# Eight-slot value-row ring for the gathered half, with a two-slot v_raw, in-place gate weights and a reordered tail

A Trainium2 kernel in raw Bass, reviewed for correctness before it was run.

## The reference

~~~python
import jax, jax.numpy as jnp
from jax import lax
import numpy as np
D_MODEL = 1024
BATCH = 1
SEQ = 1024
DEPTH = 1
ATTN_HEADS = 8
KV_HEADS = 2
HEAD_DIM = 64
ATTN_WIDTH = ATTN_HEADS * HEAD_DIM
KV_WIDTH = KV_HEADS * HEAD_DIM
CONV_CHANNELS = D_MODEL - ATTN_WIDTH
MIX_WIDTH = ATTN_WIDTH + CONV_CHANNELS
IN_WIDTH = ATTN_WIDTH + 2 * KV_WIDTH + 2 * CONV_CHANNELS
CONV_KERNEL = 31
WINDOW = 128
BLOCK = 128
ROPE_THETA = 10000.0
PEER_HEADS = 8
N_KEYS = 128
N_EXPERTS = N_KEYS * N_KEYS
PEER_QDIM = 256
PEER_TOPK = 16
PEER_BLOCK = 128
EPS = 1e-6
NEG = -1e30
kernel_name = "hymba_conformer_swa_peer_block"
def rms_norm(x, g):
    xf = x.astype(jnp.float32)
    y = xf * lax.rsqrt(jnp.mean(xf * xf, axis=-1, keepdims=True) + EPS)
    return (y * g.astype(jnp.float32)).astype(x.dtype)
def layer_norm(x, g, b):
    xf = x.astype(jnp.float32)
    mu = jnp.mean(xf, axis=-1, keepdims=True)
    xc = xf - mu
    y = xc * lax.rsqrt(jnp.mean(xc * xc, axis=-1, keepdims=True) + EPS)
    return (y * g.astype(jnp.float32) + b.astype(jnp.float32)).astype(x.dtype)
def rope(x, pos):
    half = x.shape[-1] // 2
    inv = ROPE_THETA ** (-jnp.arange(half, dtype=jnp.float32) / half)
    ang = pos.astype(jnp.float32)[:, None] * inv[None, :]
    cos = jnp.cos(ang)[None, :, None, :]
    sin = jnp.sin(ang)[None, :, None, :]
    xf = x.astype(jnp.float32)
    x1, x2 = xf[..., :half], xf[..., half:]
    return jnp.concatenate([x1 * cos - x2 * sin, x2 * cos + x1 * sin], axis=-1).astype(x.dtype)
def sliding_window_attention(q, k, v, sinks):
    B, S, H, d = q.shape
    nb = S // BLOCK
    G = H // KV_HEADS
    qb = q.reshape(B, nb, BLOCK, KV_HEADS, G, d)
    kb = k.reshape(B, nb, BLOCK, KV_HEADS, d)
    vb = v.reshape(B, nb, BLOCK, KV_HEADS, d)
    pad = ((0, 0), (1, 0), (0, 0), (0, 0), (0, 0))
    kcat = jnp.concatenate([jnp.pad(kb, pad)[:, :-1], kb], axis=2)
    vcat = jnp.concatenate([jnp.pad(vb, pad)[:, :-1], vb], axis=2)
    s = jnp.einsum('bnqhgd,bnkhd->bnhgqk', qb, kcat).astype(jnp.float32) * (d ** -0.5)
    qi = jnp.arange(BLOCK)[:, None]
    kj = jnp.arange(2 * BLOCK)[None, :]
    rel = qi + BLOCK - kj
    band = (rel >= 0) & (rel < WINDOW)
    exists = (jnp.arange(nb)[:, None, None] > 0) | (kj[None] >= BLOCK)
    mask = band[None] & exists
    s = jnp.where(mask[None, :, None, None], s, NEG)
    sink = sinks.astype(jnp.float32).reshape(KV_HEADS, G)[None, None, :, :, None, None]
    m = jnp.maximum(jnp.max(s, axis=-1, keepdims=True), sink)
    p = jnp.exp(s - m)
    p = p / (jnp.sum(p, axis=-1, keepdims=True) + jnp.exp(sink - m))
    o = jnp.einsum('bnhgqk,bnkhd->bnqhgd', p.astype(v.dtype), vcat)
    return o.reshape(B, S, H * d)
def conformer_conv(a, b, conv_w, conv_b, ln_g, ln_b):
    C = a.shape[-1]
    u = a * jax.nn.sigmoid(b)
    up = jnp.pad(u, ((0, 0), (CONV_KERNEL - 1, 0), (0, 0)))
    y = lax.conv_general_dilated(up, conv_w[:, None, :].astype(u.dtype), window_strides=(1,),
                                 padding='VALID', dimension_numbers=('NWC', 'WIO', 'NWC'),
                                 feature_group_count=C) + conv_b
    return jax.nn.silu(layer_norm(y, ln_g, ln_b))
def peer_ffn(x, w_q, sub_keys, u_tab, v_tab):
    B, S, D = x.shape
    xt = x.reshape(-1, PEER_BLOCK, D)
    def block(xb):
        T = xb.shape[0]
        q = (xb @ w_q).reshape(T, PEER_HEADS, 2, PEER_QDIM // 2)
        s = jnp.einsum('thpc,hpkc->thpk', q, sub_keys).astype(jnp.float32)
        top_s, top_i = lax.top_k(s, PEER_TOPK)
        cand = top_s[:, :, 0, :, None] + top_s[:, :, 1, None, :]
        best_s, best_c = lax.top_k(cand.reshape(T, PEER_HEADS, PEER_TOPK * PEER_TOPK), PEER_TOPK)
        i1 = jnp.take_along_axis(top_i[:, :, 0], best_c // PEER_TOPK, axis=-1)
        i2 = jnp.take_along_axis(top_i[:, :, 1], best_c % PEER_TOPK, axis=-1)
        ids = i1 * N_KEYS + i2
        g = jax.nn.softmax(best_s, axis=-1)
        ue = u_tab[ids]
        ve = v_tab[ids]
        act = jax.nn.gelu(jnp.einsum('td,thkd->thk', xb, ue).astype(jnp.float32), approximate=False)
        w = (g * act).astype(xb.dtype)
        return jnp.einsum('thk,thkd->td', w, ve)
    return lax.map(block, xt).reshape(B, S, D)
def setup_inputs(seed: int = 0) -> dict:
    key = jax.random.key(seed)
    ks = jax.random.split(key, 20)
    f32 = jnp.float32
    L = DEPTH
    def gain(k, n):
        return (1.0 + 0.02 * jax.random.normal(k, (L, n), f32))
    return {
        "x": jax.random.normal(ks[0], (BATCH, SEQ, D_MODEL), f32),
        "norm_mix_g": gain(ks[1], D_MODEL),
        "w_in": jax.random.normal(ks[2], (L, D_MODEL, IN_WIDTH), f32) * D_MODEL ** -0.5,
        "conv_w": jax.random.normal(ks[3], (L, CONV_KERNEL, CONV_CHANNELS), f32) * CONV_KERNEL ** -0.5,
        "conv_b": 0.02 * jax.random.normal(ks[4], (L, CONV_CHANNELS), f32),
        "conv_ln_g": gain(ks[5], CONV_CHANNELS),
        "conv_ln_b": 0.02 * jax.random.normal(ks[6], (L, CONV_CHANNELS), f32),
        "attn_sinks": 0.5 * jax.random.normal(ks[7], (L, ATTN_HEADS), f32),
        "attn_out_g": gain(ks[8], ATTN_WIDTH),
        "conv_out_g": gain(ks[9], CONV_CHANNELS),
        "w_out": jax.random.normal(ks[10], (L, MIX_WIDTH, D_MODEL), f32) * (0.5 * MIX_WIDTH ** -0.5),
        "norm_ffn_g": gain(ks[11], D_MODEL),
        "peer_w_q": jax.random.normal(ks[12], (L, D_MODEL, PEER_HEADS * PEER_QDIM), f32) * D_MODEL ** -0.5,
        "peer_sub_keys": jax.random.normal(ks[13], (L, PEER_HEADS, 2, N_KEYS, PEER_QDIM // 2), f32) * (PEER_QDIM // 2) ** -0.5,
        "peer_u": jax.random.normal(ks[14], (L, N_EXPERTS, D_MODEL), f32) * D_MODEL ** -0.5,
        "peer_v": jax.random.normal(ks[15], (L, N_EXPERTS, D_MODEL), f32) * 0.5,
        "final_norm_g": (1.0 + 0.02 * jax.random.normal(ks[16], (D_MODEL,), f32)),
    }
def reference(x, norm_mix_g, w_in, conv_w, conv_b, conv_ln_g, conv_ln_b, attn_sinks,
              attn_out_g, conv_out_g, w_out, norm_ffn_g, peer_w_q, peer_sub_keys,
              peer_u, peer_v, final_norm_g):
    B, S, _ = x.shape
    pos = jnp.arange(S, dtype=jnp.int32)
    splits = [ATTN_WIDTH, ATTN_WIDTH + KV_WIDTH, ATTN_WIDTH + 2 * KV_WIDTH,
              ATTN_WIDTH + 2 * KV_WIDTH + CONV_CHANNELS]
    h = x
    for l in range(DEPTH):
        hn = rms_norm(h, norm_mix_g[l])
        proj = hn @ w_in[l]
        q, k, v, ga, gb = jnp.split(proj, splits, axis=-1)
        q = rope(q.reshape(B, S, ATTN_HEADS, HEAD_DIM), pos)
        k = rope(k.reshape(B, S, KV_HEADS, HEAD_DIM), pos)
        v = v.reshape(B, S, KV_HEADS, HEAD_DIM)
        attn = sliding_window_attention(q, k, v, attn_sinks[l])
        conv = conformer_conv(ga, gb, conv_w[l], conv_b[l], conv_ln_g[l], conv_ln_b[l])
        mixed = jnp.concatenate([rms_norm(attn, attn_out_g[l]), rms_norm(conv, conv_out_g[l])], axis=-1)
        h = h + mixed @ w_out[l]
        hn = rms_norm(h, norm_ffn_g[l])
        h = h + peer_ffn(hn, peer_w_q[l], peer_sub_keys[l], peer_u[l], peer_v[l])
    return rms_norm(h, final_norm_g)
_drawn_inputs = setup_inputs
def setup_inputs(seed=0):
    import zlib
    import numpy as np
    out = dict(_drawn_inputs(seed))
    spreads = {}
    factors = {'conv_ln_b': 2.792,
     'attn_sinks': 8.0,
     'attn_out_g': 2.986,
     'conv_out_g': 2.864,
     'final_norm_g': 2.86}
    for name, (base, spread) in spreads.items():
        noise = np.random.default_rng([zlib.crc32(name.encode()), seed]).standard_normal(out[name].shape)
        drawn = base * np.exp(spread * noise) if base else spread * noise
        out[name] = __import__('jax').numpy.asarray(drawn.astype(out[name].dtype))
    for name, factor in factors.items():
        out[name] = (out[name] * factor).astype(out[name].dtype)
    return out
~~~

## The kernel before

This version passed the check below.

Parts that the change does not touch are left out, as marked.

~~~python
from contextlib import ExitStack
import concourse.bass as bass
from concourse import mybir
P = 128
D = 1024
T = 1024
DK = D // P
NT = T // P
HEADS, KVH, HD = 8, 2, 64
GQ = HEADS // KVH
CONV = 512
CC = CONV // P
TAPS = 31
PH = 8
HP = 2 * PH
NKEY = 128
TOPK = 16
EPS = 1e-6
NEG = -1e30
LOWEST = -3.0e38
HALF = T // 2
HT = HALF // P
SUB = 32
HOT = 8
HQ = HOT // 4
BLOCKS = P // HOT
RAW = 4
ROWS = 2
ROWS_CREDIT = ROWS * HQ
BANKS = 4
WIDE = 4
NCAND = WIDE * TOPK + (TOPK - WIDE) * WIDE
STEPS_PICK = 14
PICK_STEPS = 4
PICKED = list(range(NT // 2, NT)) + list(range(NT // 2))
TURN_AT = [STEPS_PICK * (i + 1) // (2 * PICK_STEPS) for i in range(NT // 2)]
GC = 4
NG = NKEY // GC
NB = NKEY // 4
WIDTH = 4 * P
KH = DK // 2
PITCH = NKEY * P
HOT_FROM = NB
HOTS = 2
VS = 4
PER_GROUP = P // (NG // HT)
CH_GATE = (0, 2, 10, 12)
CH_K, CH_V, CH_Q = 4, 5, 6
NCH = 14
NCH_ALONE = 12
LAST_C = CC - 1
CONV_STEP = 9
CONV_TAPS = 5
C_ID, C_ONE, C_IOTA, C_ROT, C_MASK0, C_MASK, C_COS, C_SIN = 0, 128, 256, 384, 512, 768, 1024, 2048
C_END = 3072
G_MIX, G_FFN, G_ATT, G_CONV, B_CONV, LN_G, LN_B, SINK, CW = 0, 8, 16, 20, 24, 28, 32, 36, 44
G_EPS = CW + CC * TAPS
G_PI = G_EPS + 1
G_END = G_PI + 1
# ... lines 60 to 63 left out
ALU = mybir.AluOpType
ACT = mybir.ActivationFunctionType
AX = mybir.AxisListType
def decoder_block(nc, x, xT, w_in, w_out, w_q, keysT, uT, uX, v_tab, consts, params, final_g, out):
    gates = nc.dram_tensor("gates", (NG, P, HALF // SUB, GC, SUB), F32, kind="Internal").ap()
    hidden = nc.dram_tensor("hidden", (HALF, PITCH), F32, kind="Internal").ap()
    hidden_items = hidden.rearrange("t (e o) -> (t e) o", o=1)
    h_rows = nc.dram_tensor("h_rows", (P, NT, D), F32, kind="Internal").ap()
# ... lines 72 to 74 left out
    def sb(name, shape, dt=F32, where=ctx):
        return where.enter_context(nc.sbuf_tensor(name, shape, dt))
    def at(offset, name, shape, dt=F32):
        with ExitStack() as there:
            if offset:
                there.enter_context(nc.sbuf_tensor(f"below_{name}", [P, offset // 4], F32))
            return there.enter_context(nc.sbuf_tensor(name, shape, dt))
    def sem(name):
        return ctx.enter_context(nc.semaphore(name))
    with ctx:
# ... lines 85 to 109 left out
        HN, MID = 32768, 65536
# ... lines 111 to 121 left out
        xraw = at(HN, "xraw", [P, 2, KH, WIDTH])
        hst = at(HN + 16384, "hst", [P, HT, WIDTH])
        hx = [at(HN + 24576, "hx0", [P, KH, WIDTH], F32R), at(MID + 8192, "hx1", [P, KH, WIDTH], F32R)]
        lx = [at(MID + 82400, "lx0", [P, KH, WIDTH], F32R), at(MID + 123360, "lx1", [P, KH, WIDTH], F32R)]
        gA = at(MID, "gA", [P, HT, P])
        hsel = at(MID + 2048, "hsel", [P, HT, P])
        selI = at(MID + 4096, "selI", [P, HT, BLOCKS, 2, HOT], BF16)
        selG = at(MID + 6144, "selG", [P, HT, P])
        cand = at(MID + 16384, "cand", [P, PH, NCAND])
# ... lines 131 to 134 left out
        bdigf = bdig[:, :, :].bitcast(F32)
        ranks = at(MID + 27136, "ranks", [P, 2, PH * TOPK], BF16)
        den = at(MID + 27648, "den", [P, 2, PH])
        idsA = at(MID + 36864, "idsA", [P, HT, P], U32)
        idsE = at(MID + 38912, "idsE", [P, HT, P], U32)
        picks = at(MID + 131552, "picks", [P, 2, PH, TOPK // 2, TOPK, 2], BF16)
        sel3 = at(MID + 139744, "sel3", [P, 3, P])
        idf = at(MID + 2048, "idf", [P, P])
        gbuf = [at(MID + 16384, "gbuf0", [P, NKEY, SUB]), at(16384, "gbuf1", [P, NKEY, SUB])]
        marks = [at(offset, f"marks{k}", [P, RAW // 2, 2, HOT // 2, NKEY, 2], BF16)
                 for k, offset in enumerate((MID + 131552, MID + 74208))]
        hot = at(0, "hot", [P, ROWS, 2, HOT, P])
        wA = at(MID + 4096, "wA", [P, HT, P])
        vring = at(HN + 8192, "vring", [P, VS, D])
        u_raw = at(HN, "u_raw", [P, 2, D])
        uh = at(HN + 24576, "uh", [P, 2, DK, P], F32R)
        ul = at(MID + 131552, "ul", [P, 2, DK, P], F32R)
        v_raw = at(MID + 8192, "v_raw", [P, GC, D])
        wh = at(MID + 24576, "wh", [P, GC, HALF], F32R)
        hg = at(MID + 32768, "hg", [P, 2, HALF])
        vh = at(MID + 40960, "vh", [P, GC, D], F32R)
        vl = at(MID + 57344, "vl", [P, GC, D], F32R)
        gt = at(MID + 74208, "gt", [P, HALF // SUB, GC, SUB])
        wl = at(MID + 82400, "wl", [P, GC, HALF], F32R)
        fg = at(MID + 123360, "fg", [P, D])
        fjunk = at(MID + 127456, "fjunk", [P, D])
        ps = ctx.enter_context(nc.psum_tensor("ps", [P, 8, 512], F32))
        def candidate_sums(i):
            st = s16[:, i, :, :].rearrange("p (h s) k -> p h s k", s=2)
            return [(cand[:, :, a0 * TOPK:a0 * TOPK + na * nb].rearrange("p h (a b) -> p h a b", a=na),
                     st[:, :, 0, a0:a0 + na].unsqueeze(3).to_broadcast([P, PH, na, nb]),
                     st[:, :, 1, 0:nb].unsqueeze(2).to_broadcast([P, PH, na, nb]))
                    for a0, na, nb in ((0, WIDE, TOPK), (WIDE, TOPK - WIDE, WIDE))]
        def flat(t):
            return t[:, :, :].rearrange("p n k -> p (n k)")
        def bank2(b):
            return ps[:, b:b + 2, :].rearrange("p b n -> p (b n)")
        consts_in, rope_in, params_in = sem("consts_in"), sem("rope_in"), sem("params_in")
# ... lines 173 to 213 left out
        STEPS = [(n, g) for n in range(NT) for g in range(KVH)]
        NS = len(STEPS)
        PART_STEPS = 9
# ... lines 217 to 219 left out
        def _(sp):
# ... lines 221 to 227 left out
            for c in range(4, NCH):
                sp.wait_ge(proj_ready, c - 3)
                sp.dma_start(wbuf[:, c % 4, :, :], w_in[c]).then_inc(w_in_slot[c % 4], 16)
            sp.dma_start(acc[:, 0:HT, :], x[0:HALF, :].rearrange("(n p) d -> p n d", p=P)).then_inc(x_in[0], 16)
            sp.wait_ge(part_ready, 4)
            sp.dma_start(wide[:, :, :], w_out).then_inc(wout_in, 16)
            sp.wait_ge(ao_t, NT)
            sp.dma_start(acc[:, HT:NT, :], x[HALF:T, :].rearrange("(n p) d -> p n d", p=P)).then_inc(x_in[1], 16)
            def load_wq(m):
                if m >= 2:
# ... lines 238 to 250 left out
            def write_gates(m):
                sp.wait_ge(gp_free, (m + 1) * (SUB // 4) + BANKS)
                sp.dma_start(gates[:, :, m, :, :].rearrange("g p c t -> p g (c t)"),
                             gbuf[m % 2][:, :, :].rearrange("p (g c) t -> p g (c t)", c=GC)).then_inc(gates_out[m % 2], 16)
            load_wq(0)
            load_wq(1)
# ... lines 257 to 275 left out
            for b in range(2):
                sp.wait_ge(gates_out[b], 16 * (HALF // SUB // 2))
            sp.wait_ge(gp_ready, HT * BLOCKS * HQ + ROWS_CREDIT)
            def load_rows(half):
                sp.dma_start(acc[:, half * HT:(half + 1) * HT, :],
                             h_rows[:, half * HT:(half + 1) * HT, :]).then_inc(rows_in[half], 16)
            def load_gates(g):
                sp.dma_start(gt[:, :, :, :], gates[g]).then_inc(g_in, 16)
            def load_group(g, first=False):
                for c in range(GC):
                    n = g * GC + c
                    if not first or c >= 2:
                        sp.wait_ge(uh_ready, n - 1)
                        sp.wait_ge(ul_ready, n - 1)
                        sp.dma_start(u_raw[:, c % 2, :], uT[g * GC + c]).then_inc(u_in[c % 2], 16)
                    if not first:
                        sp.wait_ge(vh_ready, n - GC + 1)
                        sp.wait_ge(vl_ready, n - GC + 1)
                    sp.dma_start(v_raw[:, c, :], v_tab[g * GC + c]).then_inc(v_in[c], 16)
                    if first and c == 0:
                        load_gates(g)
                if not first:
                    sp.wait_ge(w_ready, g * GC)
                    load_gates(g)
            sp.wait_ge(h1_ready, NB * HT)
            load_group(0, first=True)
            load_rows(1)
            load_rows(0)
            sp.dma_start(fg[:, :], final_g.partition_broadcast(P)).then_inc(fg_in, 16)
            with sp.Fori(1, NG) as g:
                load_group(g)
            for n in range(NT):
# ... lines 308 to 311 left out
        def _(pool):
            nc.gpsimd.memset(ubuf[:, :, 0:TAPS - 1], 0.0)
            nc.gpsimd.memset(kT[:, 0:P], 0.0)
            nc.gpsimd.memset(vv[:, 0, :], 0.0).then_inc(pads_ready, 1)
            pool.wait_ge(pads_ready, 1)
            for c in (0, 2):
                u, y = ubuf[:, c, TAPS - 1:], hnT[:, 4 + c, :]
                pool.wait_ge(gate_out, 2 * c + 2)
                nc.gpsimd.tensor_tensor(u, u, y, ALU.mult)
                pool.drain()
# ... lines 322 to 330 left out
            for m in range(HP):
                pool.wait_ge(wqh_ready, m + 1)
                nc.gpsimd.tensor_tensor(wql[:, m % 2, :, :], wqbuf[:, m % 2, :, :], wqh[:, m % 2, :, :].bitcast(F32),
                                        ALU.subtract).then_inc(wql_ready, 1)
            pool.sem_inc(hot_scaled, RAW)
            for n in range(HT * BLOCKS):
                i, b = divmod(n, BLOCKS)
                pool.wait_ge(hot_eq, n + 1)
                pool.wait_ge(gp_ready, (n + 1) * HQ)
                gate = selG[:, i, b * HOT:(b + 1) * HOT].rearrange("p (c e) -> p c e", e=2)
                nc.gpsimd.tensor_tensor(hot[:, b % ROWS, 1, :, :].rearrange("p (c e) k -> p c e k", e=2),
                                        marks[b % RAW // 2][:, b % 2, 1, :, :, :].rearrange("p c k e -> p c e k"),
                                        gate.unsqueeze(3).to_broadcast([P, HOT // 2, 2, NKEY]),
                                        ALU.mult).then_inc(hot_scaled, 1)
            def gather_value(c, j):
                if c and j == 0:
                    pool.wait_ge(act_ready, c)
                n, k = divmod(c * PER_GROUP + j, P)
                nc.gpsimd.indirect_dma_start(
                    out=hsel[:, n, k:k + 1], out_offset=None, in_=hidden_items,
                    in_offset=bass.IndirectOffsetOnAxis(ap=idsE[:, n, k:k + 1], axis=0)).then_inc(el_in, 16)
            def gather_values(c):
                for j in range(PER_GROUP):
                    gather_value(c, j)
            def gather_row(q):
                if q >= VS:
                    pool.wait_ge(cb_done, q - VS + 1)
                n, k = divmod(q, P)
                nc.gpsimd.indirect_dma_start(
                    out=vring[:, q % VS, :], out_offset=None, in_=v_rows,
                    in_offset=bass.IndirectOffsetOnAxis(ap=idsA[:, n, k:k + 1], axis=0)).then_inc(v_got[q % VS], 16)
            pool.wait_ge(ids_ready, HT)
            for n in range(HT):
                pool.wait_ge(hst_out[n], 16 * NB)
            gather_values(0)
            gather_values(1)
            pool.wait_ge(lx_ready, 2 * NB)
            for c in range(NG):
                for j in range(PER_GROUP + VS):
                    if j < PER_GROUP:
                        gather_row(c * PER_GROUP + j)
                    if j >= VS and c + 2 < NG:
                        gather_value(c + 2, j - VS)
        @block.scalar
        def _(act):
            for k in range(DK):
                act.wait_ge(xT_in[k], 16)
                if k >= 2:
                    act.wait_ge(sq_used, k - 1)
                nc.scalar.activation(tmp[:, k % 2, :], wide[:, k, :], ACT.Square).then_inc(sq_ready, 1)
            act.wait_ge(sq_used, DK)
            act.wait_ge(params_in, 16)
            nc.scalar.activation(rb[:, :], bank2(0), ACT.Sqrt, bias=par[:, G_EPS:G_PI], scale=1.0 / D).then_inc(rms_root, 1)
            def copy_raw(r, blk):
                act.wait_ge(proj_ready, blk + 1)
                if r >= 2:
                    act.wait_ge(rope_done, r - 1)
                nc.scalar.copy(tmp[:, r % 2, :], bank2(2 * (blk % 2))).then_inc(raw_ready, 1)
            def gated(c):
                act.wait_ge(proj_ready, CH_GATE[c] + 1)
                nc.scalar.copy(ubuf[:, c, TAPS - 1:], bank2(0)).then_inc(gate_out, 1)
                act.wait_ge(proj_ready, CH_GATE[c] + 2)
                nc.scalar.activation(hnT[:, 4 + c, :], bank2(2), ACT.Sigmoid).then_inc(gate_out, 1)
            gated(0)
            gated(1)
            copy_raw(0, CH_K)
            act.wait_ge(proj_ready, CH_V + 1)
            nc.scalar.copy(vv[:, 1:NT + 1, :].rearrange("p n d -> p (n d)"), bank2(2 * (CH_V % 2))).then_inc(v_copied, 1)
            for j in range(GQ):
                copy_raw(1 + j, CH_Q + j)
            gated(2)
            def copy_part(j):
                act.wait_ge(part_ready, j + 1)
                t0 = j % 2 * HALF
                dst = ubuf[:, LAST_C, TAPS - 1 + t0:TAPS - 1 + t0 + HALF] if j < 2 else hnT[:, 4 + LAST_C, t0:t0 + HALF]
                nc.scalar.copy(dst, ps[:, 7, :]).then_inc(part_out, 1)
                if j == 3:
                    act.drain()
# ... lines 409 to 420 left out
            for s in range(NS + 1):
                if s < NS:
                    probs(s)
                if s:
                    act.wait_ge(pt_ready, s)
                    if s >= 2:
                        act.wait_ge(o_ready, s - 1)
                    nc.scalar.copy(pT[:, :, :].rearrange("p j q -> p (j q)"), bank2(4)).then_inc(pt_copied, 1)
                if s % 2 == 0 and 2 <= s <= 8:
                    copy_part(s // 2 - 1)
# ... lines 431 to 441 left out
            act.wait_ge(ln_sum, 1)
            nc.scalar.mul(rb[:, :], bank2(0), 1.0 / CONV).then_inc(ln_stat, 1)
            for n in range(4, NT):
                scale_out(n)
# ... lines 446 to 452 left out
            act.wait_ge(ln_used, CC)
            nc.scalar.activation(rb[:, :], bank2(0), ACT.Sqrt, bias=par[:, G_EPS:G_PI], scale=1.0 / CONV).then_inc(ln_stat, 1)
            for c in range(CC):
                act.wait_ge(ln_y, CC + c + 1)
# ... lines 457 to 462 left out
            act.wait_ge(ln_used, 2 * CC)
            nc.scalar.activation(rb[:, :], bank2(0), ACT.Sqrt, bias=par[:, G_EPS:G_PI], scale=1.0 / CONV).then_inc(ln_stat, 1)
            def root(n):
                act.wait_ge(h_ready, n + 1)
# ... lines 467 to 470 left out
            def split_wq(m):
                act.wait_ge(wq_in_slot[m % 2], 16 * (m // 2 + 1))
                if m >= 2:
                    act.wait_ge(q_ready, 2 * m - 2)
                nc.scalar.copy(wqh[:, m % 2, :, :], wqbuf[:, m % 2, :, :]).then_inc(wqh_ready, 1)
            def high_x(half, k):
                nc.scalar.copy(xh[half][:, k, :], hnT[:, k, half * HALF:(half + 1) * HALF]).then_inc(xh_ready, 1)
            act.wait_ge(ln_y, 3 * CC)
            split_wq(0)
# ... lines 480 to 493 left out
            def copy_query(m, half):
                act.wait_ge(q_ready, 2 * m + half + 1)
                if m >= 2:
                    act.wait_ge(ks_ready, 2 * (m - 2) + half + 1)
                nc.scalar.copy(qc[:, m % 2, half * HALF:(half + 1) * HALF], ps[:, 2 * (m % 2) + half, :]).then_inc(q_copied, 1)
            for m in range(HP):
                for half in range(2):
# ... lines 501 to 503 left out
            def high_u(hb):
# ... lines 505 to 510 left out
                elif hb >= 2:
                    act.wait_ge(x_half, b)
                nc.scalar.copy(hx[hb % 2][:, :, :], xraw[:, hb % 2, :, :]).then_inc(hx_ready, 1)
            def evict(b, n):
                act.wait_ge(h1_ready, b * HT + n + 1)
                if b:
                    act.wait_ge(hst_out[n], 16 * b)
                nc.scalar.copy(hst[:, n, :], ps[:, n, :]).then_inc(h1_free, 1)
            def exps(i):
                act.wait_ge(best_ready, i + 1)
                nc.scalar.activation(best[:, :, :], best[:, :, :], ACT.Exp).then_inc(exp_ready, 1)
            def selected(i):
                act.wait_ge(selT_ps, i + 1)
                if True:
                    nc.scalar.copy(selI[:, i, :, :, :], ps[:, 4, 0:2 * P].rearrange("p (d b t) -> p b d t", d=2, b=BLOCKS))
                    nc.scalar.copy(selG[:, i, :], ps[:, 4, 2 * P:3 * P]).then_inc(selT_ready, 1)
            def gather(n):
                i, b = divmod(n, BLOCKS)
                m = n * HOT // SUB
                if b * HOT % SUB == 0 and m >= 2:
                    act.wait_ge(gates_out[m % 2], m // 2 * 16)
                for e in range(HQ):
                    t0 = b * HOT % SUB + e * 4
# ... lines 534 to 536 left out
            def plain(i, b):
# ... lines 538 to 540 left out
                nc.scalar.copy(hot[:, b % ROWS, 0, :, :].rearrange("p (c e) k -> p c e k", e=2),
                               marks[b % RAW // 2][:, b % 2, 0, :, :, :].rearrange("p c k e -> p c e k")).then_inc(hot_plain, 1)
            def split_half(hb):
                if hb < 2 * NB:
# ... lines 545 to 573 left out
            def gelu_values(c):
                act.wait_ge(el_in, 16 * PER_GROUP * (c + 1))
                hs = hsel[:, :, :].rearrange("p n k -> p (n k)")[:, bass.ds(c * PER_GROUP, PER_GROUP)]
                nc.scalar.activation(hs, hs, ACT.Gelu).then_inc(act_ready, 1)
            def split_u(g, c):
                act.wait_ge(u_in[c % 2], 16 * (g * (GC // 2) + c // 2 + 1))
                nc.scalar.copy(uh[:, c % 2, :, :].rearrange("p k e -> p (k e)"), u_raw[:, c % 2, :]).then_inc(uh_ready, 1)
            act.wait_ge(h1_ready, NB * HT)
            split_u(0, 0)
            split_u(0, 1)
            gelu_values(0)
            def group(g, first=False, last=False):
                if not first:
                    act.wait_ge(op_ready, g * 8)
                for c in range(GC):
                    n = g * GC + c
                    act.wait_ge(v_in[c], 16 * (g + 1))
                    nc.scalar.copy(vh[:, c, :], v_raw[:, c, :]).then_inc(vh_ready, 1)
                    act.wait_ge(hp_ready, n + 1)
                    if not first or c >= 2:
                        act.wait_ge(wl_ready, n - 1)
                    nc.scalar.activation(hg[:, c % 2, :], ps[:, c % 2, :], ACT.Gelu).then_inc(gelu_ready, 1)
                    act.wait_ge(w_ready, n + 1)
                    nc.scalar.copy(wh[:, c, :], hg[:, c % 2, :]).then_inc(wh_ready, 1)
                    if c == 1 and not last:
                        gelu_values(g + 1)
                    if c < 2:
                        split_u(g, c + 2)
                    elif not last:
                        split_u(g + 1, c - 2)
            def final_squares(n):
                nc.scalar.activation(fjunk[:, :], acc[:, n, :], ACT.Square, accum_out=small[:, n:n + 1])
                act.drain()
            def final_root(n0, n1):
                nc.scalar.activation(small[:, 8 + n0:8 + n1], small[:, n0:n1], ACT.Sqrt, bias=par[:, G_EPS:G_PI],
                                     scale=1.0 / D).then_inc(f_root, 1)
            group(0, first=True)
            with act.Fori(1, NG - 1) as g:
                group(g)
            act.wait_ge(a_done, HT - 1)
            for n in range(HT - 1):
                final_squares(n)
            final_root(0, HT - 1)
            group(NG - 1, last=True)
            act.wait_ge(a_done, HT)
            final_squares(HT - 1)
            final_root(HT - 1, HT)
            for t in range(HT):
                act.wait_ge(op_free, (NG - 1) * 8 + HT + t + 1)
                final_squares(HT + t)
                final_root(HT + t, HT + t + 1)
        @block.vector
        def _(dve):
            dve.wait_ge(rms_root, 1)
            nc.vector.reciprocal(rb[:, :], rb[:, :])
            dve.drain()
            for k in range(DK):
                nc.vector.scalar_tensor_tensor(out=wide[:, k, :], in0=wide[:, k, :], scalar=par[:, G_MIX + k:G_MIX + k + 1],
                                               in1=rb[:, :], op0=ALU.mult, op1=ALU.mult).then_inc(hn_ready, 1)
            dve.wait_ge(pads_ready, 1)
            def gate_values(c):
                u = ubuf[:, c, TAPS - 1:]
                dve.wait_ge(gate_out, 2 * c + 2)
                nc.vector.tensor_tensor(u, u, hnT[:, 4 + c, :], ALU.mult)
            def first_tap(c):
                dve.drain()
# ... lines 640 to 663 left out
            def soft(s):
# ... lines 665 to 671 left out
                nc.vector.scalar_tensor_tensor(
                    out=sm[:, m, :, :], in0=bank2(2 * (s % 2)).rearrange("p (j k) -> p j k", j=GQ), scalar=float(HD) ** -0.5,
                    in1=mask.unsqueeze(1).to_broadcast([P, GQ, 2 * P]), op0=ALU.mult, op1=ALU.add).then_inc(sc_free, 1)
                dve.drain()
                nc.vector.tensor_reduce(att[:, b, 0, :], sm[:, m, :, :], AX.X, ALU.max)
# ... lines 677 to 681 left out
            def weighted(s):
# ... lines 683 to 689 left out
                nc.vector.tensor_tensor(
                    o_all[:, n, g * 256:(g + 1) * 256].rearrange("p (j d) -> p j d", j=GQ),
                    ps[:, out_bank(s), 0:256].rearrange("p (j d) -> p j d", j=GQ),
                    att[:, b, 5, :].unsqueeze(2).to_broadcast([P, GQ, HD]), ALU.mult).then_inc(o_done, 1)
            for s in range(NS + 2):
                if s < NS:
# ... lines 696 to 706 left out
            def mixed_out(n):
                dve.wait_ge(ao_t, n + 1)
                nc.vector.tensor_tensor(
                    hnT[:, 0:4, n * P:(n + 1) * P], ps[:, 2 + n % 2, :].rearrange("p (m t) -> p m t", m=4),
                    par[:, G_ATT:G_ATT + 4].unsqueeze(2).to_broadcast([P, 4, P]), ALU.mult).then_inc(ao_mixed, 1)
            def add_attention(n):
                dve.wait_ge(x_in[n // HT], 16)
                dve.wait_ge(at_ready, n + 1)
                nc.vector.tensor_tensor(acc[:, n, :], acc[:, n, :], bank2(4 + 2 * (n % 2)), ALU.add).then_inc(at_added, 1)
            dve.wait_ge(ao_root, 1)
            nc.vector.reciprocal(small[:, 16:24], small[:, 8:16]).then_inc(ao_rec, 1)
# ... lines 718 to 726 left out
            for c in range(CC):
                y = hnT[:, 4 + c, :]
                nc.vector.tensor_tensor(y, y, rb[:, :], ALU.mult).then_inc(ln_y, 1)
            for n in range(3):
                add_attention(n)
# ... lines 732 to 734 left out
            for c in range(CC):
                y = hnT[:, 4 + c, :]
                nc.vector.scalar_tensor_tensor(out=y, in0=y, scalar=par[:, G_CONV + c:G_CONV + c + 1], in1=rb[:, :],
                                               op0=ALU.mult, op1=ALU.mult).then_inc(ln_y, 1)
            for n in range(3, NT):
                add_attention(n)
            def normed(n):
                dve.wait_ge(h_t, n + 1)
                nc.vector.tensor_tensor(
                    hnT[:, :, n * P:(n + 1) * P], bank2(4 + 2 * (n % 2)).rearrange("p (m t) -> p m t", m=DK),
                    par[:, G_FFN:G_FFN + DK].unsqueeze(2).to_broadcast([P, DK, P]), ALU.mult).then_inc(hnT_ready, 1)
            def low_x(half, k):
                dve.wait_ge(xh_ready, half * DK + k + 1)
                nc.vector.tensor_tensor(xl[half][:, k, :], hnT[:, k, half * HALF:(half + 1) * HALF],
                                        xh[half][:, k, :].bitcast(F32), ALU.subtract).then_inc(xl_ready, 1)
            for n in range(NT):
                dve.wait_ge(wo_ready, n + 1)
                nc.vector.tensor_tensor(acc[:, n, :], acc[:, n, :], bank2(2 * (n % 2)), ALU.add).then_inc(h_ready, 1)
                if n:
                    normed(n - 1)
# ... lines 755 to 877 left out
            def mark(i, b):
# ... lines 879 to 881 left out
                dve.wait_ge(hot_plain, n + 1)
                dve.wait_ge(hot_scaled, n + 1)
                nc.vector.tensor_tensor(
                    marks[b % RAW // 2][:, b % 2, :, :, :, :].rearrange("p d c k e -> p (d c) k e"),
                    selI[:, i, b, :, :].rearrange("p d (c e) -> p (d c) e", e=2).unsqueeze(2)
                    .to_broadcast([P, HOT, NKEY, 2]),
                    iota2[:, :, :].unsqueeze(1).to_broadcast([P, HOT, NKEY, 2]), ALU.is_equal).then_inc(hot_eq, 1)
            for hb in range(2 * NB):
                low_wide(hb)
                for k in range(PICK_STEPS * hb, PICK_STEPS * (hb + 1)):
                    if k < NT * STEPS_PICK:
                        pick(*divmod(k, STEPS_PICK))
                if hb >= HOT_FROM:
                    if hb == HOT_FROM:
                        dve.drain()
                    for n in range((hb - HOT_FROM) * HOTS, (hb - HOT_FROM + 1) * HOTS):
                        mark(*divmod(n, BLOCKS))
            dve.wait_ge(h1_ready, NB * HT)
            def weights(c):
                dve.wait_ge(act_ready, c + 1)
                cs = bass.ds(c * PER_GROUP, PER_GROUP)
                nc.vector.tensor_tensor(flat(wA)[:, cs], flat(hsel)[:, cs], flat(gA)[:, cs], ALU.mult).then_inc(wA_ready, 1)
            def low_u(g, c):
                n = g * GC + c
                dve.wait_ge(uh_ready, n + 1)
                nc.vector.tensor_tensor(ul[:, c % 2, :, :].rearrange("p k e -> p (k e)"), u_raw[:, c % 2, :],
                                        uh[:, c % 2, :, :].rearrange("p k e -> p (k e)").bitcast(F32),
                                        ALU.subtract).then_inc(ul_ready, 1)
            low_u(0, 0)
            low_u(0, 1)
            weights(0)
            def combine(n, e, j, fresh=False):
                g = e + n * (NG // HT)
                dve.wait_ge(v_got[j % VS], 16 * (g * (PER_GROUP // VS) + j // VS + 1))
                w = wA[:, n, bass.ds(e * PER_GROUP + j, 1)]
                if j == 0:
                    dve.wait_ge(wA_ready, g + 1)
                if fresh:
                    if n:
                        dve.wait_ge(a_done, n)
                    nc.vector.tensor_scalar(bank2(6), vring[:, j % VS, :], w, None, ALU.mult).then_inc(cb_done, 1)
                else:
                    dve.wait_ge(cb_done, g * PER_GROUP + j)
                    nc.vector.scalar_tensor_tensor(out=bank2(6), in0=vring[:, j % VS, :], scalar=w, in1=bank2(6),
                                                   op0=ALU.mult, op1=ALU.add).then_inc(cb_done, 1)
            def group(n, e, first=False, last=False):
                g = e + n * (NG // HT)
                fresh = isinstance(e, int) and e == 0
                js = iter(range(PER_GROUP))
                for c in range(GC):
                    m = g * GC + c
                    dve.wait_ge(vh_ready, m + 1)
                    nc.vector.tensor_tensor(vl[:, c, :], v_raw[:, c, :], vh[:, c, :].bitcast(F32),
                                            ALU.subtract).then_inc(vl_ready, 1)
                    if c == 0:
                        dve.wait_ge(g_in, 16 * (g + 1))
                    dve.wait_ge(gelu_ready, m + 1)
                    nc.vector.tensor_tensor(hg[:, c % 2, :].rearrange("p (s t) -> p s t", t=SUB),
                                            hg[:, c % 2, :].rearrange("p (s t) -> p s t", t=SUB),
                                            gt[:, :, c, :], ALU.mult).then_inc(w_ready, 1)
                    combine(n, e, next(js), fresh and c == 0)
                    dve.wait_ge(wh_ready, m + 1)
                    nc.vector.tensor_tensor(wl[:, c, :], hg[:, c % 2, :], wh[:, c, :].bitcast(F32),
                                            ALU.subtract).then_inc(wl_ready, 1)
                    if c == 3 and not last:
                        weights(g + 1)
                    if c < 2:
                        low_u(g, c + 2)
                    elif not last:
                        low_u(g + 1, c - 2)
                for k in range(8):
                    if k < 4 if last else k % 2 == 0:
                        combine(n, e, next(js))
                    if last and k < 4:
                        combine(n, e, next(js))
                    dve.wait_ge(op_ready, g * 8 + k + 1)
                    dst = acc[:, HT + k % HT, (k // HT) * 512:(k // HT + 1) * 512]
                    nc.vector.tensor_tensor(dst, dst, ps[:, 2 + k % 4, :], ALU.add).then_inc(op_free, 1)
                    if k < 4 if last else True:
                        combine(n, e, next(js))
                    if last and k == 3:
                        finish(n)
            def finish(n):
                dve.wait_ge(cb_done, (n + 1) * P)
                nc.vector.tensor_tensor(acc[:, n, :], acc[:, n, :], bank2(6), ALU.add).then_inc(a_done, 1)
            def final_tiles(n0, n1, roots):
                dve.wait_ge(f_root, roots)
                nc.vector.reciprocal(small[:, 16 + n0:16 + n1], small[:, 8 + n0:8 + n1])
                dve.drain()
                for n in range(n0, n1):
                    nc.vector.scalar_tensor_tensor(out=acc[:, n, :], in0=acc[:, n, :], scalar=small[:, 16 + n:17 + n],
                                                   in1=fg[:, :], op0=ALU.mult, op1=ALU.mult).then_inc(f_ready, 1)
            for n in range(HT):
                group(n, 0, first=n == 0)
                with dve.Fori(1, NG // HT - (n == HT - 1)) as e:
                    group(n, e)
                if n < HT - 1:
                    finish(n)
            dve.wait_ge(fg_in, 16)
            final_tiles(0, HT - 1, 1)
            group(HT - 1, NG // HT - 1, last=True)
            for n in range(HT - 1, NT):
                final_tiles(n, n + 1, n - HT + 3)
        @block.tensor
        def _(pe):
            mm = nc.tensor.matmul
            pe.wait_ge(consts_in, 16)
            def sum_rows(bank, src, k, n):
                for hb in range(2):
                    last = mm(ps[:, bank + hb, :], ones, src[:, hb * 512:(hb + 1) * 512], start=k == 0, stop=k == n - 1)
                return last
            for k in range(DK):
                pe.wait_ge(sq_ready, k + 1)
                sum_rows(0, tmp[:, k % 2, :], k, DK).then_inc(sq_used, 1)
            def rotate(r):
# ... lines 997 to 999 left out
                for hb in range(2):
                    last = mm(ps[:, 4 + hb, :], con[:, C_ROT:C_ROT + P], tmp[:, r % 2, hb * 512:(hb + 1) * 512],
                              start=True, stop=True)
                last.then_inc(rot_ready, 1)
            pe.wait_ge(rms_root, 1)
# ... lines 1005 to 1182 left out
            def hot_block(n):
                b = n % BLOCKS
                pe.wait_ge(hot_plain, n + 1 + RAW)
                pe.wait_ge(hot_scaled, n + 1 + RAW)
                for e in range(HQ):
                    pe.wait_ge(gp_free, n * HQ + e + 1)
# ... lines 1189 to 1209 left out
            for hb in range(2 * NB):
# ... lines 1211 to 1213 left out
                if hb % 2:
                    for i in range(HT):
                        if TURN_AT[i] == hb // 2:
                            turn_selected(i)
            def group(g, first=False):
                for c in range(GC):
                    n = g * GC + c
                    pe.wait_ge(ul_ready, n + 1)
                    pe.wait_ge(uh_ready, n + 1)
                    if not first or c >= 2:
# ... lines 1224 to 1228 left out
                    last.then_inc(hp_ready, 1)
                def second(k, cs):
                    tt, dh = k % HT, k // HT
                    for c in cs:
# ... lines 1233 to 1248 left out
            pe.wait_ge(h1_free, NB * HT)
            pe.wait_ge(gp_free, HT * BLOCKS * HQ + BANKS)
            group(0, first=True)
            with pe.Fori(1, NG) as g:
                group(g)
_INS = ["x", "norm_mix_g", "w_in", "conv_w", "conv_b", "conv_ln_g", "conv_ln_b", "attn_sinks", "attn_out_g",
        "conv_out_g", "w_out", "norm_ffn_g", "peer_w_q", "peer_sub_keys", "peer_u", "peer_v", "final_norm_g"]
def constants():
# ... lines 1257 to 1271 left out
    con[:, C_COS:C_COS + T] = np.tile(np.cos(ang.astype(np.float64)), (P // half, 1))
    con[:, C_SIN:C_SIN + T] = np.tile(np.sin(ang.astype(np.float64)), (P // half, 1))
    return con
def kernel(**inputs):
# ... lines 1276 to 1295 left out
    params = np.concatenate(
        [cols(a["norm_mix_g"][0]), cols(a["norm_ffn_g"][0]), cols(a["attn_out_g"][0]), cols(a["conv_out_g"][0]),
         cols(a["conv_b"][0]), cols(a["conv_ln_g"][0]), cols(a["conv_ln_b"][0]),
         np.tile(a["attn_sinks"][0][None, :], (P, 1)), conv_w, np.full((P, 1), EPS, np.float32),
# ... lines 1300 to 1305 left out
    for name, v in data.items():
        arrays[f"in_{name}"] = np.ascontiguousarray(v)
        args.append(nc.dram_tensor(f"in_{name}", v.shape, mybir.dt.from_np(v.dtype), kind="ExternalInput").ap())
    args.append(nc.dram_tensor("out_y", (T, D), F32, kind="ExternalOutput").ap())
# ... lines 1310 to 1313 left out
~~~

## The change

The change deepens the ring of gathered value rows from four slots to eight, so that more indirect row gathers are in flight ahead of the Vector engine's `combine`. Room for the extra slots comes from halving `v_raw` to `VR = 2` slots, writing the gate products back into `hsel` instead of `wA`, and moving `fjunk` over `u_raw`. Pool gains waits so that the new slots are free of their earlier tenants. The final squares move behind the last group, and the first three output tiles are normalised inside it.

~~~diff
--- before.py
+++ after.py
@@ -41,9 +41,10 @@
 KH = DK // 2
 PITCH = NKEY * P
 HOT_FROM = NB
 HOTS = 2
-VS = 4
+VS = 8
+VR = 2
 PER_GROUP = P // (NG // HT)
 CH_GATE = (0, 2, 10, 12)
 CH_K, CH_V, CH_Q = 4, 5, 6
 NCH = 14
@@ -143,22 +144,22 @@
         gbuf = [at(MID + 16384, "gbuf0", [P, NKEY, SUB]), at(16384, "gbuf1", [P, NKEY, SUB])]
         marks = [at(offset, f"marks{k}", [P, RAW // 2, 2, HOT // 2, NKEY, 2], BF16)
                  for k, offset in enumerate((MID + 131552, MID + 74208))]
         hot = at(0, "hot", [P, ROWS, 2, HOT, P])
-        wA = at(MID + 4096, "wA", [P, HT, P])
-        vring = at(HN + 8192, "vring", [P, VS, D])
+        vring = [at(offset, f"vring{k}", [P, D]) for k, offset in enumerate(
+            (HN + 8192, HN + 12288, HN + 16384, HN + 20480, MID + 16384, MID + 20480, MID + 127456, MID + 4096))]
         u_raw = at(HN, "u_raw", [P, 2, D])
         uh = at(HN + 24576, "uh", [P, 2, DK, P], F32R)
         ul = at(MID + 131552, "ul", [P, 2, DK, P], F32R)
-        v_raw = at(MID + 8192, "v_raw", [P, GC, D])
+        v_raw = at(MID + 8192, "v_raw", [P, VR, D])
         wh = at(MID + 24576, "wh", [P, GC, HALF], F32R)
         hg = at(MID + 32768, "hg", [P, 2, HALF])
         vh = at(MID + 40960, "vh", [P, GC, D], F32R)
         vl = at(MID + 57344, "vl", [P, GC, D], F32R)
         gt = at(MID + 74208, "gt", [P, HALF // SUB, GC, SUB])
         wl = at(MID + 82400, "wl", [P, GC, HALF], F32R)
         fg = at(MID + 123360, "fg", [P, D])
-        fjunk = at(MID + 127456, "fjunk", [P, D])
+        fjunk = at(HN, "fjunk", [P, D])
         ps = ctx.enter_context(nc.psum_tensor("ps", [P, 8, 512], F32))
         def candidate_sums(i):
             st = s16[:, i, :, :].rearrange("p (h s) k -> p h s k", s=2)
             return [(cand[:, :, a0 * TOPK:a0 * TOPK + na * nb].rearrange("p h (a b) -> p h a b", a=na),
@@ -287,12 +288,12 @@
                     if not first or c >= 2:
                         sp.wait_ge(uh_ready, n - 1)
                         sp.wait_ge(ul_ready, n - 1)
                         sp.dma_start(u_raw[:, c % 2, :], uT[g * GC + c]).then_inc(u_in[c % 2], 16)
-                    if not first:
-                        sp.wait_ge(vh_ready, n - GC + 1)
-                        sp.wait_ge(vl_ready, n - GC + 1)
-                    sp.dma_start(v_raw[:, c, :], v_tab[g * GC + c]).then_inc(v_in[c], 16)
+                    if not first or c >= VR:
+                        sp.wait_ge(vh_ready, n - VR + 1)
+                        sp.wait_ge(vl_ready, n - VR + 1)
+                    sp.dma_start(v_raw[:, c % VR, :], v_tab[g * GC + c]).then_inc(v_in[c], 16)
                     if first and c == 0:
                         load_gates(g)
                 if not first:
                     sp.wait_ge(w_ready, g * GC)
@@ -356,16 +357,19 @@
                 if q >= VS:
                     pool.wait_ge(cb_done, q - VS + 1)
                 n, k = divmod(q, P)
                 nc.gpsimd.indirect_dma_start(
-                    out=vring[:, q % VS, :], out_offset=None, in_=v_rows,
+                    out=vring[q % VS][:, :], out_offset=None, in_=v_rows,
                     in_offset=bass.IndirectOffsetOnAxis(ap=idsA[:, n, k:k + 1], axis=0)).then_inc(v_got[q % VS], 16)
             pool.wait_ge(ids_ready, HT)
             for n in range(HT):
                 pool.wait_ge(hst_out[n], 16 * NB)
             gather_values(0)
             gather_values(1)
             pool.wait_ge(lx_ready, 2 * NB)
+            pool.wait_ge(hot_scaled, HT * BLOCKS + RAW)
+            for b in range(2):
+                pool.wait_ge(gates_out[b], 16 * (HALF // SUB // 2))
             for c in range(NG):
                 for j in range(PER_GROUP + VS):
                     if j < PER_GROUP:
                         gather_row(c * PER_GROUP + j)
@@ -587,9 +591,9 @@
                     act.wait_ge(op_ready, g * 8)
                 for c in range(GC):
                     n = g * GC + c
                     act.wait_ge(v_in[c], 16 * (g + 1))
-                    nc.scalar.copy(vh[:, c, :], v_raw[:, c, :]).then_inc(vh_ready, 1)
+                    nc.scalar.copy(vh[:, c, :], v_raw[:, c % VR, :]).then_inc(vh_ready, 1)
                     act.wait_ge(hp_ready, n + 1)
                     if not first or c >= 2:
                         act.wait_ge(wl_ready, n - 1)
                     nc.scalar.activation(hg[:, c % 2, :], ps[:, c % 2, :], ACT.Gelu).then_inc(gelu_ready, 1)
@@ -609,13 +613,14 @@
                                      scale=1.0 / D).then_inc(f_root, 1)
             group(0, first=True)
             with act.Fori(1, NG - 1) as g:
                 group(g)
+            group(NG - 1, last=True)
             act.wait_ge(a_done, HT - 1)
+            act.wait_ge(ul_ready, NKEY)
             for n in range(HT - 1):
                 final_squares(n)
             final_root(0, HT - 1)
-            group(NG - 1, last=True)
             act.wait_ge(a_done, HT)
             final_squares(HT - 1)
             final_root(HT - 1, HT)
             for t in range(HT):
@@ -899,9 +904,9 @@
             dve.wait_ge(h1_ready, NB * HT)
             def weights(c):
                 dve.wait_ge(act_ready, c + 1)
                 cs = bass.ds(c * PER_GROUP, PER_GROUP)
-                nc.vector.tensor_tensor(flat(wA)[:, cs], flat(hsel)[:, cs], flat(gA)[:, cs], ALU.mult).then_inc(wA_ready, 1)
+                nc.vector.tensor_tensor(flat(hsel)[:, cs], flat(hsel)[:, cs], flat(gA)[:, cs], ALU.mult).then_inc(wA_ready, 1)
             def low_u(g, c):
                 n = g * GC + c
                 dve.wait_ge(uh_ready, n + 1)
                 nc.vector.tensor_tensor(ul[:, c % 2, :, :].rearrange("p k e -> p (k e)"), u_raw[:, c % 2, :],
@@ -912,27 +917,27 @@
             weights(0)
             def combine(n, e, j, fresh=False):
                 g = e + n * (NG // HT)
                 dve.wait_ge(v_got[j % VS], 16 * (g * (PER_GROUP // VS) + j // VS + 1))
-                w = wA[:, n, bass.ds(e * PER_GROUP + j, 1)]
+                w = hsel[:, n, bass.ds(e * PER_GROUP + j, 1)]
                 if j == 0:
                     dve.wait_ge(wA_ready, g + 1)
                 if fresh:
                     if n:
                         dve.wait_ge(a_done, n)
-                    nc.vector.tensor_scalar(bank2(6), vring[:, j % VS, :], w, None, ALU.mult).then_inc(cb_done, 1)
+                    nc.vector.tensor_scalar(bank2(6), vring[j % VS][:, :], w, None, ALU.mult).then_inc(cb_done, 1)
                 else:
                     dve.wait_ge(cb_done, g * PER_GROUP + j)
-                    nc.vector.scalar_tensor_tensor(out=bank2(6), in0=vring[:, j % VS, :], scalar=w, in1=bank2(6),
+                    nc.vector.scalar_tensor_tensor(out=bank2(6), in0=vring[j % VS][:, :], scalar=w, in1=bank2(6),
                                                    op0=ALU.mult, op1=ALU.add).then_inc(cb_done, 1)
             def group(n, e, first=False, last=False):
                 g = e + n * (NG // HT)
                 fresh = isinstance(e, int) and e == 0
                 js = iter(range(PER_GROUP))
                 for c in range(GC):
                     m = g * GC + c
                     dve.wait_ge(vh_ready, m + 1)
-                    nc.vector.tensor_tensor(vl[:, c, :], v_raw[:, c, :], vh[:, c, :].bitcast(F32),
+                    nc.vector.tensor_tensor(vl[:, c, :], v_raw[:, c % VR, :], vh[:, c, :].bitcast(F32),
                                             ALU.subtract).then_inc(vl_ready, 1)
                     if c == 0:
                         dve.wait_ge(g_in, 16 * (g + 1))
                     dve.wait_ge(gelu_ready, m + 1)
@@ -960,8 +965,11 @@
                     if k < 4 if last else True:
                         combine(n, e, next(js))
                     if last and k == 3:
                         finish(n)
+                    if last and k == 5:
+                        dve.wait_ge(fg_in, 16)
+                        final_tiles(0, HT - 1, 1)
             def finish(n):
                 dve.wait_ge(cb_done, (n + 1) * P)
                 nc.vector.tensor_tensor(acc[:, n, :], acc[:, n, :], bank2(6), ALU.add).then_inc(a_done, 1)
             def final_tiles(n0, n1, roots):
@@ -976,10 +984,8 @@
                 with dve.Fori(1, NG // HT - (n == HT - 1)) as e:
                     group(n, e)
                 if n < HT - 1:
                     finish(n)
-            dve.wait_ge(fg_in, 16)
-            final_tiles(0, HT - 1, 1)
             group(HT - 1, NG // HT - 1, last=True)
             for n in range(HT - 1, NT):
                 final_tiles(n, n + 1, n - HT + 3)
         @block.tensor
~~~

## The check

The check is the build for the chip, then a run in the instruction-level simulator with its race detector on. The run must end, and the outputs must be finite and agree with the reference within bounds. The ways it can end:

A. it passes
B. a data race: two accesses to the same memory (SBUF, PSUM or DRAM) that nothing orders, a PSUM bank conflict among them
C. a semaphore race: a wait that different increments can meet, or an increment or clear that is not ordered with a wait and can change what the wait sees
D. deadlock or hang: instructions wait on each other for ever, whether the build finds the cycle, the simulator stops, or the run times out
E. NaN or inf turns up in an output or on the way
F. wrong values: finite, but they differ from the reference by more than the check allows
G. a read of memory that was never written or still holds another tile's data, or an access out of bounds
H. the build refuses the kernel: no space, an operand or instruction that the hardware rules do not allow, or a check of the builder such as low-precision accumulation
I. the chip stops the program with an error

## The review, before the run

Sizes: GC = 4, NG = 32, PER_GROUP = 16, VS = 8, VR = 2, HT = 4.

**Ring slots against earlier tenants.**
- Slots 0 to 3 keep their old place over `xraw` and `hst`. The `lx_ready` and `hst_out` waits cover them.
- Slots 4 and 5 (MID+16384 to MID+24576) lie on `gbuf0`. Pool now waits for `gates_out[b]` at 16 * 8 = 128 on both semaphores, which is their full count. The shrunken `v_raw` ends exactly at MID+16384.
- Slot 6 (MID+127456) lies on the upper half of `lx1`, which PE reads. `hst_out[n]` at 16 * NB implies the last `evict`, which follows `h1_ready` for block 31, so those matmuls have ended.
- Slot 7 (MID+4096 to MID+8192) covers `selI` and `selG`. `hot_scaled` at HT * BLOCKS + RAW = 68 is the full count. Each of those Pool operations waited for `hot_eq`, so the DVE reads of `selI` are over too.

**Ring counts.** `v_got[j % VS]` is awaited at 16 * (2g + j // 8 + 1), with two gathers per slot per group. Reuse waits `cb_done` at q - 7, so the old row has been consumed. `gather_value(c + 2, j - VS)` still runs over 0 to 15.

**`hsel` in place.** `weights` touches 16 columns after their Gelu, and later gathers write other columns. `combine` waits `wA_ready` before using the pointer scalar. Safe.

**`fjunk` on `u_raw[0]`.** ACT waits `ul_ready` at NKEY, after its own last `split_u`, so both readers are done. The DVE wait on `f_root` at k == 5 comes after `finish` at k == 3. ACT has everything it needs to leave its last group, so this wait closes.

**`v_raw` with two slots.** Chunk n reuses the slot of chunk n - 2. The waits `vh_ready` and `vl_ready` at n - VR + 1 = n - 1 are the right values for the data. What they do to SP's order needs a trace, because SP blocks in program order and `load_gates(g)` for g >= 1 still stands after the loop over c.

Group 0 runs. Its gates are loaded at c == 0, v(2) needs count 1, and v(3) needs count 2.

Group 1 has n = 4 to 7:
- SP issues u(4), v(4) (counts >= 3), u(5) and v(5) (counts >= 4). Group 0 supplies all of these.
- v(6) needs `vh_ready` and `vl_ready` >= 5. These are vh(4) and vl(4), made at c = 0 of group 1. DVE computes `vl` before its `g_in` wait, so this passes.
- v(7) needs `vh_ready` >= 6 and `vl_ready` >= 6, which are vh(5) and vl(5), made at c = 1 of group 1.
- ACT reaches vh(5) only after c = 0, where it stands at `act.wait_ge(w_ready, n + 1)`, that is 5.
- The fifth `w_ready` is DVE's gate product for c = 0 of group 1. It is behind `dve.wait_ge(g_in, 16 * (g + 1))`, that is 32. DVE's vl(5) is behind the same wait.
- `g_in` stands at 16. Its second increment comes from `load_gates(1)`, which SP issues only after v(7).

The cycle is SP (v(7)) → ACT (`w_ready` 5) → DVE (`g_in` 32) → SP. Nothing else increments `g_in`. The old code waited for n - GC + 1 = 4 at n = 7, which group 0 had already met, so loading the gates last was harmless with four slots. With two slots the gates must be issued before the c = 3 value load, where their own `w_ready` wait at g * GC is already satisfiable.

The least trustworthy place is `load_group`: the new `vh_ready`/`vl_ready` waits ahead of the unchanged trailing `load_gates(g)`. No race or bad operand turned up in the work before group 1, so the stall should be the first failure.

Chances: A 2%, B 2%, C 1%, D 92%, E 0.5%, F 1%, G 0.5%, H 1%, I 0%.

Forecast: D.

## The result

The version deadlocked.

~~~text
DeadlockException: Deadlock detected!
simulate(): machine quiescent with 6 timeline(s) still parked — deadlock:
  core 0 I-1315: parked on SemWait { wait: SyncWait { sync_type: semaphore, id: 200, ant_name: Some("cb_done"), wait_mode: sem_ge_imm, wait_value: Some(17), wait_reg: None }, receive_overhead_ns: 8 }
  core 0 I-16886: parked on SemWait { wait: SyncWait { sync_type: semaphore, id: 219, ant_name: Some("ul_ready"), wait_mode: sem_ge_reg, wait_value: None, wait_reg: Some("PE_tmp_16882") }, receive_overhead_ns: 12 }
  core 0 I-17089: parked on DeviceAcquire { device: Engine { engine: Activation, component: WAIT_STAGE }, role: OTHER, parts: DeviceParts { mask: 65535, mode: 0 } }
  core 0 I-620: parked on SemWait { wait: SyncWait { sync_type: semaphore, id: 220, ant_name: Some("vh_ready"), wait_mode: sem_ge_reg, wait_value: None, wait_reg: Some("SP_tmp_600") }, receive_overhead_ns: 0 }
  core 0 I-6306: parked on SemWait { wait: SyncWait { sync_type: semaphore, id: 224, ant_name: Some("w_ready"), wait_mode: sem_ge_reg, wait_value: None, wait_reg: Some("Activation_tmp_6298") }, receive_overhead_ns: 8 }
  core 0 I-8898: parked on SemWait { wait: SyncWait { sync_type: semaphore, id: 217, ant_name: Some("g_in"), wait_mode: sem_ge_reg, wait_value: None, wait_reg: Some("DVE_tmp_8895") }, receive_overhead_ns: 11 }
  Core 0: ACT waits for DVE, DVE waits for SP, SP waits for ACT.
  The program has branches, so an instruction said to be still to come may never run.
  Core 0: ACT is stuck at I-6306 (TensorCopy, kernel.py:601): w_ready (Sem224) is 4 and must be >= 5. DVE I-8899 (TensorTensor, kernel.py:944) would add 1, but comes 1 instruction after I-8898, where DVE is stuck; 31 more instructions would add to it.
  Core 0: DVE is stuck at I-8898 (EventSemaphore, just before kernel.py:944): g_in (Sem217) is 16 and must be >= 32. SP I-627 (DMACopy, kernel.py:284) would add 16, but comes 3 instructions after I-620, where SP is stuck.
  Core 0: SP is stuck at I-620 (EventSemaphore, just before kernel.py:295): vh_ready (Sem220) is 5 and must be >= 6. ACT I-6295 (TensorCopy, kernel.py:595) adds 1 on each pass of its loop, and ACT is stuck in that loop at I-6306; 7 more instructions would add to it.
  Core 0: PL is stuck at I-1315 (RegisterMove, just before kernel.py:360): cb_done (Sem200) is 16 and must be >= 17. DVE I-8911 (TensorScalarPtr, kernel.py:930) would add 1, but comes 6 instructions after I-8898, where DVE is stuck; 127 more instructions would add to it.
[cut]
~~~

## The repair

A later version passed the same check. Against the failing version:

~~~diff
--- before.py
+++ after.py
@@ -287,23 +287,22 @@
                     n = g * GC + c
                     if not first or c >= 2:
                         sp.wait_ge(uh_ready, n - 1)
                         sp.wait_ge(ul_ready, n - 1)
                         sp.dma_start(u_raw[:, c % 2, :], uT[g * GC + c]).then_inc(u_in[c % 2], 16)
                     if not first or c >= VR:
                         sp.wait_ge(vh_ready, n - VR + 1)
                         sp.wait_ge(vl_ready, n - VR + 1)
                     sp.dma_start(v_raw[:, c % VR, :], v_tab[g * GC + c]).then_inc(v_in[c], 16)
-                    if first and c == 0:
+                    if c == (0 if first else 1):
+                        if not first:
+                            sp.wait_ge(w_ready, g * GC)
                         load_gates(g)
-                if not first:
-                    sp.wait_ge(w_ready, g * GC)
-                    load_gates(g)
             sp.wait_ge(h1_ready, NB * HT)
             load_group(0, first=True)
             load_rows(1)
             load_rows(0)
             sp.dma_start(fg[:, :], final_g.partition_broadcast(P)).then_inc(fg_in, 16)
             with sp.Fori(1, NG) as g:
                 load_group(g)
             for n in range(NT):
                 sp.wait_ge(f_ready, n + 1)
~~~

## Why

The fault lies in `load_group`, in how two pieces of code combine. The change gave `v_raw` two slots (`VR = 2`) and tightened the value-load waits to `sp.wait_ge(vh_ready, n - VR + 1)` and the same for `vl_ready`. It left the `load_gates(g)` of every later group after the loop over c. SP takes its waits in program order, so the gates of a group now stand behind a value load that depends on progress inside that same group.

**Code order.** In group 1, n runs from 4 to 7.
- SP: the wait for v(7) comes first, and `load_gates(1)` comes after the loop.
- ACT: vh(4) comes first, then `act.wait_ge(w_ready, n + 1)` with n = 4, then vh(5).
- DVE: vl(4) comes first, then `dve.wait_ge(g_in, 16 * (g + 1))` with g = 1, then the gate product that raises `w_ready`, then vl(5).

**Arithmetic.** Group 0 leaves `vh_ready`, `vl_ready` and `w_ready` at 4 and `g_in` at 16.
- v(4) and v(5) need counts of 3 and 4, which group 0 has supplied.
- v(6) needs 5, which vh(4) and vl(4) supply, since both come before the blocked waits.
- v(7) needs 6, so it needs vh(5). ACT reaches vh(5) only when `w_ready` is 5.
- The fifth `w_ready` needs `g_in` at 32. Only `load_gates(1)` gives that, and SP issues it after v(7).

These are the tool's numbers: `vh_ready` is 5 and must be >= 6, `w_ready` is 4 and must be >= 5, and `g_in` is 16 and must be >= 32. The missing gate load, I-627, "comes 3 instructions after I-620, where SP is stuck". The cycle the tool prints is ACT on DVE, DVE on SP, SP on ACT.

Pool is a victim. Its wait for `cb_done` at 17 belongs to row q = 24, since q - 8 + 1 = 17. The 16 combines of group 0 are done, and the next one comes after DVE's blocked gate product. PE is parked on `ul_ready`, and the values of that wait are not printed.

**Why the old order worked.** With four slots the wait for v(7) was n - GC + 1 = 4. Group 0 had already met that, so gates loaded last could not be blocked by their own group.

**The repair.** The lines `if c == (0 if first else 1):`, the nested `sp.wait_ge(w_ready, g * GC)` and the moved `load_gates(g)` put the gates of every group after the first right after v(g * GC + 1), and the trailing copy goes. In group 1 everything before that point needs only group 0's work: v(5) needs 4, and the `w_ready` wait needs 4. DVE then gets its gates, `w_ready` reaches 5, ACT makes vh(5), DVE makes vl(5), and v(7) can pass.

This is a cure and not a silencing. `gt` is still overwritten only after all the earlier group's gate products, and the two-slot protection of `v_raw` stays as it was. For group 0 the condition is still c == 0, so nothing changes there. The diff shown holds nothing else, and that version passed.

The evidence does not settle whether the deeper ring or the new tail gains any time. The failing run stopped before it could test the moved final squares or any combine after group 0. Only the pass of the later version speaks for them.

## On a chip

It would hang on a chip too. The cycle is made of semaphore waits that the code itself makes impossible to meet, and the Trainium skill's page "Debugging Trainium Hangs" names an unsatisfiable set of semaphore waits as a cause of kernel hangs. No chip run is shown.

## The review in hindsight

The review was right in cause and letter. What decided it was following SP in program order past the point where the slot counts looked correct: it accepted n - VR + 1 as "the right values for the data" and still asked what stood behind that wait. Writing the counts for n = 4 to 7 separated v(6), which passes because `vl` comes before the `g_in` wait, from v(7), which needs vh(5).

Its predicted wait values of 6, 5 and 32, and its count of 16 for `g_in`, match the tool's report. Its remedy, to issue the gates before the c = 3 value load, agrees with the repair, which issues them after the c = 1 load. The run gives no ground to correct any other step, though it stopped too early to test the review's findings on the tail.

## What to carry to other kernels

When a ring of buffers is made shallower, recheck every later instruction on the queue that issues its loads, and not only whether the reuse wait protects the data. A load that once waited on the previous group may now wait on the current one, and anything behind it in program order that the current group needs can close a cycle. Write the wait values for the first steady trip, and check that none of them depends on work that itself waits for something issued later on that queue. Here that meant moving the gate load ahead of the first load that depends on its own group's gated work.
